# A change to a kernel

A Trainium2 kernel in Tile for eight cores. Each change is traced through the code before it is run; then its result is given, and at the end why.

## The inputs

From the reference program:

~~~python
D_MODEL = 1024
BATCH = 1
SEQ = 1024
DEPTH = 2
MIX_WIDTH = D_MODEL
ATT_WIDTH = MIX_WIDTH // 2
FOURIER_WIDTH = MIX_WIDTH - ATT_WIDTH
N_HEADS = 8
HEAD_DIM = ATT_WIDTH // (2 * N_HEADS)
V_HEAD_DIM = 2 * HEAD_DIM
N_FGROUPS = 4
FGROUP_DIM = FOURIER_WIDTH // N_FGROUPS
IN_COLS = 3 * ATT_WIDTH + FOURIER_WIDTH
D_FF = ((8 * D_MODEL + 3 * 256 - 1) // (3 * 256)) * 256
Q_BLOCK = 128
LN_EPS = 1e-5
SUBLN_EPS = 1e-5
ALPHA = (2.0 * DEPTH) ** 0.25
BETA = (8.0 * DEPTH) ** -0.25
LAMBDA_STD = 0.1
kernel_name = 'hymba_diffattn_fnet_deepnorm_encoder'
_drawn_inputs = setup_float32
def setup_float32(seed: int = 0) -> dict:
    key = jax.random.key(0)
    ks = jax.random.split(key, 16)
    f32 = jnp.float32
    nrm = lambda k, shape: jax.random.normal(k, shape, f32)
    return {
        'x': nrm(ks[0], (BATCH, SEQ, D_MODEL)),
        'ln_in_g': 1.0 + 0.01 * nrm(ks[1], (D_MODEL,)),
        'ln_in_b': 0.01 * nrm(ks[2], (D_MODEL,)),
        'w_in': nrm(ks[3], (DEPTH, D_MODEL, IN_COLS)) * D_MODEL ** -0.5,
        'lam_params': LAMBDA_STD * nrm(ks[4], (DEPTH, 4, HEAD_DIM)),
        'subln_g': 1.0 + 0.01 * nrm(ks[5], (DEPTH, V_HEAD_DIM)),
        'w_f': nrm(ks[6], (DEPTH, N_FGROUPS, FGROUP_DIM, FGROUP_DIM)) * FGROUP_DIM ** -0.5,
        'b_f': 0.01 * nrm(ks[7], (DEPTH, FOURIER_WIDTH)),
        'w_o': nrm(ks[8], (DEPTH, MIX_WIDTH, D_MODEL)) * (MIX_WIDTH ** -0.5 * BETA),
        'ln1_g': 1.0 + 0.01 * nrm(ks[9], (DEPTH, D_MODEL)),
        'ln1_b': 0.01 * nrm(ks[10], (DEPTH, D_MODEL)),
        'w_gu': nrm(ks[11], (DEPTH, D_MODEL, 2 * D_FF)) * D_MODEL ** -0.5,
        'w_down': nrm(ks[12], (DEPTH, D_FF, D_MODEL)) * (D_FF ** -0.5 * BETA),
        'ln2_g': 1.0 + 0.01 * nrm(ks[13], (DEPTH, D_MODEL)),
        'ln2_b': 0.01 * nrm(ks[14], (DEPTH, D_MODEL)),
    }
def setup_float32(seed=0):
    import zlib
    import numpy as np
    out = dict(_drawn_inputs(seed))
    spreads = {}
    factors = {'ln_in_g': 4.741,
     'ln_in_b': 2.824,
     'lam_params': 4.736,
     'subln_g': 35.763,
     'b_f': 33.919,
     'ln1_g': 3.685,
     'ln1_b': 3.479,
     'ln2_g': 3.815,
     'ln2_b': 3.603}
    for name, (base, spread) in spreads.items():
        noise = np.random.default_rng([zlib.crc32(name.encode()), seed]).standard_normal(out[name].shape)
        drawn = base * np.exp(spread * noise) if base else spread * noise
        out[name] = __import__('jax').numpy.asarray(drawn.astype(out[name].dtype))
    for name, factor in factors.items():
        out[name] = (out[name] * factor).astype(out[name].dtype)
    return out
def setup_inputs():
    return {k: jnp.asarray(v).astype(jnp.bfloat16) for k, v in setup_float32(0).items()}
~~~

## The kernel

This version passes the check below.

~~~python
import math
import numpy as np
import concourse.bass as bass
from concourse import mybir
BF = mybir.dt.bfloat16
H = mybir.dt.float16
F = mybir.dt.float32
FR = mybir.dt.float32r
AF = mybir.ActivationFunctionType
OP = mybir.AluOpType
AX = mybir.AxisListType
GROUPS = [list(range(8))]
ALPHA = (2.0 * 2) ** 0.25
EPS = 1e-5
NB = 12
def input_shard_spec():
    eight = ("core_a", "core_b", "hbm")
    return {
        "x": (None, eight, None),
        "w_f": (None, ("core_a", "core_b"), None, "hbm"),
        "b_f": (None, eight),
    }
def _tables():
    n = np.arange(1024)
    tt = np.arange(512).reshape(256, 2).T.reshape(512)
    ang = 2 * np.pi * ((np.outer(n[:512], tt)) % 1024) / 1024
    cs = np.stack([np.cos(ang) / 32, np.sin(ang) / 32])
    cs = cs.reshape(2, 4, 128, 512).transpose(2, 0, 1, 3).reshape(128, 2 * 4 * 512)
    m = np.arange(128)
    ang = 2 * np.pi * ((np.outer(m, m)) % 128) / 128
    cc = np.stack([np.cos(ang), np.sin(ang)]).transpose(1, 0, 2).reshape(128, 256) / math.sqrt(128)
    alt = np.where(n % 2 == 0, 1.0, -1.0).reshape(8, 128).T / 32
    ident = np.eye(128)
    small = np.concatenate([cc, ident, alt], 1).astype(np.float16)
    slopes = 2.0 ** -np.arange(1, 9)
    aug = np.zeros((8, 3, 2, 1024), np.float32)
    for c in range(8):
        s = slopes[c]
        aug[c, 0, 0] = s * n
        aug[c, 0, 1] = 1
        aug[c, 1, 0] = -1
        aug[c, 1, 1] = s * n
        aug[c, 2, 0] = 1
        aug[c, 2, 1] = -s * n
    d = -2.0 * np.maximum(m[None, :] - m[:, None], 0)
    diag = np.stack([s * d for s in slopes]).astype(np.float16)
    return cs.astype(np.float16), small, aug, diag, ident.astype(np.float32)
def kernel(tc, ins, outs):
    nc = tc.nc
    V, S, G, T = nc.vector, nc.scalar, nc.gpsimd, nc.tensor
    cs_np, small_np, aug_np, diag_np, ident_np = _tables()
    cs_d = nc.inline_tensor(cs_np, name="cs_tab")
    small_d = nc.inline_tensor(small_np, name="small_tab")
    aug_d = nc.inline_tensor(aug_np, name="aug_tab")
    diag_d = nc.inline_tensor(diag_np, name="diag_tab")
    ident_d = nc.inline_tensor(ident_np, name="ident_tab")
    pid = nc.scalar.partition_id()
    from contextlib import ExitStack, contextmanager
    with ExitStack() as es:
        cp = es.enter_context(tc.sbuf_pool(name="const", bufs=1))
        wp = es.enter_context(tc.sbuf_pool(name="wring", bufs=NB))
        ap = es.enter_context(tc.sbuf_pool(name="acts", bufs=1))
        tp = es.enter_context(tc.sbuf_pool(name="tmp", bufs=3))
        pp = es.enter_context(tc.psum_pool(name="psc", bufs=1))
        cur = [None]
        def bank(pool, tag, bufs, dt=F, cols=512):
            return pool.tile([128, cols], dt, tag=tag, bufs=bufs, name="ps" + tag)
        def bA():
            return bank(cur[0], "A", 3)
        def bB():
            return bank(cur[0], "B", 3)
        def bS():
            return bank(cur[0], "S", 3, F, 1024)
        def bC():
            return bank(pp, "C", 2)
        def bCh():
            return bank(pp, "C", 2, H, 1024)
        def phase(name):
            @contextmanager
            def f():
                with tc.psum_pool(name=name, bufs=1) as p:
                    cur[0] = p
                    yield
                cur[0] = None
            return f()
        pieces = {}
        gate = [None]
        def gated(d):
            if gate[0] is not None:
                tc.add_manual_dep(d.ins, gate[0].ins.name, mybir.DependencyInfo(mybir.DependencyClass.Sync, mybir.DependencyReason.DATA), reason="gate")
            return d
        def dma(out, in_):
            return gated(nc.sync.dma_start(out=out, in_=in_))
        def wtile(key):
            t = wp.tile([128, 4096], BF, tag="w", name="w")
            pieces[key] = t
            return t
        def load_in(l, half, q):
            w = ins["w_in"][l].rearrange("(k p) n -> p k n", p=128)
            c0 = 1024 if half == "vu" else 0
            t = wtile((l, half, q))
            dma(out=t[:].rearrange("p (k n) -> p k n", k=4), in_=w[:, 4 * q:4 * q + 4, c0:c0 + 1024])
        def load_o(l):
            wa = ins["w_o"][l, 0:512].rearrange("(r p) n -> p r n", p=64)
            wf = ins["w_o"][l, 512:1024].rearrange("(r p) n -> p r n", p=64)
            for q in range(2):
                t = wtile((l, "o", q))
                tv = t[:].rearrange("p (k n) -> p k n", k=4)
                dma(out=tv[0:64], in_=wa[:, 4 * q:4 * q + 4, :])
                dma(out=tv[64:128], in_=wf[:, 4 * q:4 * q + 4, :])
        def load_ffn(l):
            wg = ins["w_gu"][l].rearrange("(k p) n -> p k n", p=128)
            wd = ins["w_down"][l].rearrange("(k p) n -> p k n", p=128)
            for i in range(6):
                for j in (2 * i, 2 * i + 1):
                    if j < 11:
                        t = wtile((l, "gu", j))
                        tv = t[:].rearrange("p (k n) -> p k n", k=8)
                        dma(out=tv[:, :, 0:256], in_=wg[:, :, 256 * j:256 * j + 256])
                        dma(out=tv[:, :, 256:512], in_=wg[:, :, 2816 + 256 * j:2816 + 256 * j + 256])
                t = wtile((l, "dn", i))
                n = min(4, 22 - 4 * i)
                dma(out=t[:, 0:n * 1024].rearrange("p (k n) -> p k n", k=n), in_=wd[:, 4 * i:4 * i + n, :])
        bc = {}
        bcsrc = {"in_g": ins["ln_in_g"][:], "in_b": ins["ln_in_b"][:]}
        for l in range(2):
            for n in ("ln1_g", "ln1_b", "ln2_g", "ln2_b"):
                bcsrc[f"{n}{l}"] = ins[n][l]
        def load_bc(*keys):
            for key in keys:
                t = ap.tile([128, 1024], BF, tag="bc", bufs=4, name="bc")
                dma(out=t[:], in_=bcsrc[key].unsqueeze(0).to_broadcast([128, 1024]))
                bc[key] = t
        xt = cp.tile([128, 1024], BF, name="xt")
        nc.sync.dma_start(out=xt[:], in_=ins["x"][0])
        load_bc("in_g", "in_b")
        load_in(0, "qk", 0)
        ident32 = cp.tile([128, 128], F, name="ident32")
        nc.scalar.dma_start(out=ident32[:], in_=ident_d[:, :])
        QK3 = cp.tile([128, 3, 1024], FR, name="QK3")
        Q, KL, KR = QK3[:, 0, :], QK3[:, 1, :], QK3[:, 2, :]
        for b in (32, 96):
            nc.scalar.dma_start(out=QK3[b:b + 2].bitcast(F), in_=aug_d[bass.ds(pid, 1)].rearrange("o i r n -> (o r) i n"))
        load_in(0, "qk", 1)
        D = cp.tile([128, 128], H, name="D")
        nc.scalar.dma_start(out=D[:], in_=diag_d[bass.ds(pid, 1)].rearrange("o r n -> (o r) n"))
        load_in(0, "vu", 0)
        load_in(0, "vu", 1)
        small = cp.tile([128, 392], H, name="small")
        nc.sync.dma_start(out=small[:], in_=small_d[:, :])
        lamt = cp.tile([128, 256], BF, name="lamt")
        nc.sync.dma_start(out=lamt[:], in_=ins["lam_params"].rearrange("l a d -> (l a d)").unsqueeze(0).to_broadcast([128, 256]))
        wf_sb = cp.tile([128, 2, 64], BF, name="wf_sb")
        nc.sync.dma_start(out=wf_sb[:], in_=ins["w_f"].rearrange("l o c d -> c (l o) d"))
        prow = cp.tile([32, 128], BF, name="prow")
        G.memset(prow[:], 0.0)
        nc.sync.dma_start(out=prow[0:2, 0:64], in_=ins["subln_g"][:, :])
        nc.sync.dma_start(out=prow[0:2, 64:128], in_=ins["b_f"][:, :])
        nc.sync.dma_start(out=prow[2:4, 0:64], in_=ins["b_f"][:, :])
        CS = cp.tile([128, 2, 4, 512], H, name="CS")
        ident16 = small[:, 256:384]
        cch = small[:, 0:256].rearrange("p (a c) -> p a c", a=2)
        alt = small[:, 384:392]
        nhalf = cp.tile([128, 8], F, name="nhalf")
        G.memset(nhalf[:], -0.5)
        aident = cp.tile([128, 128], F, name="aident")
        G.tensor_scalar(out=aident[:], in0=ident32[:], scalar1=ALPHA, scalar2=None, op0=OP.mult)
        v_sb = cp.tile([128, 8, 64], H, name="v_sb")
        u_sb = cp.tile([128, 8, 128], H, name="u_sb")
        mixR = cp.tile([128, 8, 128], H, name="mixR")
        qsc = cp.tile([128, 1], F, name="qsc")
        V.memset(qsc[0:64, :], 32.0 ** -0.5)
        V.memset(qsc[64:128, :], 1.0)
        HALF = (slice(0, 512), slice(512, 1024))
        def ln_begin(zh, g):
            st = tp.tile([128, 2, 6], F, name="st")
            for i in range(2):
                V.bn_stats(out=st[:, i, :], in_=zh[i])
            mv = tp.tile([128, 2], F, name="mv")
            V.bn_aggr(out=mv[:], in_=st[:])
            ve = tp.tile([128, 1], F, name="ve")
            V.tensor_scalar(out=ve[:], in0=mv[:, 1:2], scalar1=EPS, scalar2=None, op0=OP.add)
            rs = tp.tile([128, 1], F, name="rs")
            G.tensor_tensor(out=rs[:], in0=ve[:], in1=nhalf[:, 0:1], op=OP.pow)
            A = ap.tile([128, 1024], F, name="A")
            for i in range(2):
                V.scalar_tensor_tensor(out=A[:, HALF[i]], in0=zh[i], scalar=mv[:, 0:1], in1=bc[g][:, HALF[i]], op0=OP.subtract, op1=OP.mult)
            return A, rs
        def ln_end(out, A, rs, b, i):
            V.scalar_tensor_tensor(out=out[:, HALF[i]], in0=A[:, HALF[i]], scalar=rs[:], in1=bc[b][:, HALF[i]], op0=OP.mult, op1=OP.add)
        def to_inproj(zh, g, b):
            A, rs = ln_begin(zh, g)
            hres = ap.tile([128, 1024], F, tag="hres", bufs=2, name="hres")
            hi = ap.tile([128, 8, 128], H, name="hi")
            lo = ap.tile([128, 8, 128], H, name="lo")
            pss = []
            for i in range(2):
                ln_end(hres, A, rs, b, i)
                ps = bB()
                pss.append(ps)
                for k in range(4):
                    kt = 4 * i + k
                    T.transpose(ps[:, 128 * k:128 * k + 128], hres[:, 128 * kt:128 * kt + 128], ident32[:])
                S.activation(hi[:, 4 * i:4 * i + 4, :].rearrange("p k r -> p (k r)"), ps[:], AF.Copy)
            for i in range(2):
                V.tensor_tensor(
                    out=lo[:, 4 * i:4 * i + 4, :].rearrange("p k r -> p (k r)"),
                    in0=pss[i][:],
                    in1=hi[:, 4 * i:4 * i + 4, :].rearrange("p k r -> p (k r)"),
                    op=OP.subtract,
                )
            return hi, lo, hres
        def inproj(l, hi, lo):
            qk = ap.tile([128, 8, 128], FR, name="qk")
            banks = [bA(), bA()]
            for half in range(2):
                w = pieces[(l, "qk", half)][:].rearrange("p (k n) -> p k n", k=4)
                for x, src in enumerate((hi, lo)):
                    for s in range(8):
                        p = banks[s // 4]
                        o = 128 * (s % 4)
                        for k in range(4):
                            for side in range(2):
                                T.matmul(
                                    p[64 * side:64 * side + 64, o:o + 128],
                                    lhsT=w[:, k, 512 * side + 64 * s:512 * side + 64 * s + 64],
                                    rhs=src[:, 4 * half + k, :],
                                    start=(half == 0 and x == 0 and s % 4 == 0 and k == 0),
                                    stop=(half == 1 and x == 1 and s % 4 == 3 and k == 3),
                                    skip_group_check=True,
                                )
            S.activation(qk[:, 0:4, :].rearrange("p s r -> p (s r)"), banks[0][:], AF.Copy, scale=qsc[:])
            V.tensor_scalar(out=qk[:, 4:8, :].rearrange("p s r -> p (s r)"), in0=banks[1][:], scalar1=qsc[:], scalar2=None, op0=OP.mult)
            pat = "R p S f -> S p R f"
            v3 = lambda t, b: t[b:b + 32, :].rearrange("p (r f) -> p r f", r=8)
            with tc.collective(replica_groups=GROUPS, shared_outs=[v_sb[:], u_sb[:], QK3[:]], sems=3) as cc:
                n = [0, 0]
                for m, dst, p0 in ((0, Q, 0), (0, KL, 64), (1, KR, 64)):
                    for c in range(2):
                        n[m] += cc.remote_dma_broadcast_einops(v3(dst, 64 * c), qk[p0 + 32 * c:p0 + 32 * c + 32], remote_sem=cc.sems[m], rearrange=pat)
                trig = cc.last_trigger
                if l == 0:
                    gate[0] = trig
                    for a in range(2):
                        dma(out=CS[:, a].rearrange("p k n -> p (k n)"), in_=cs_d[:, 2048 * a:2048 * a + 2048])
                    gate[0] = None
                pv, pu = bB(), bB()
                for kt in range(8):
                    w = pieces[(l, "vu", kt // 4)][:].rearrange("p (k n) -> p k n", k=4)
                    for i, p in enumerate((pv, pu)):
                        T.matmul(p[:], lhsT=hi[:, kt, :], rhs=w[:, kt % 4, 512 * i:512 * i + 512], start=kt == 0, stop=kt == 7)
                vs = ap.tile([128, 8, 64], H, name="vs")
                us = ap.tile([128, 8, 128], H, name="us")
                usv = us[:].rearrange("p (g h) c -> p g h c", h=2)
                puv = pu[:].rearrange("p (g c) -> p g c", g=4)
                S.activation(usv[:, :, 0, :], puv, AF.Copy)
                V.tensor_copy(vs[:], pv[:].rearrange("p (s d) -> p s d", s=8))
                G.tensor_copy(usv[:, :, 1, :], usv[:, :, 0, :])
                cc.wait_inc(cc.sems[0], n[0], acquire=[QK3[:, 0:2]])
                m = cc.remote_dma_broadcast_einops(v_sb[:], vs[:], remote_sem=cc.sems[2], rearrange=pat)
                m += cc.remote_dma_broadcast_einops(u_sb[:], us[:], remote_sem=cc.sems[2], rearrange=pat)
                trig = cc.last_trigger
                cc.wait_inc(cc.sems[1], n[1], acquire=[QK3[:, 2:3]])
                cc.wait_inc(cc.sems[2], m, acquire=[v_sb[:], u_sb[:]])
            return trig
        def fourier_weights(l):
            ab = ap.tile([128, 2, 128], H, tag="ab", bufs=2, name="ab")
            ps = bC()
            for i in range(2):
                T.matmul(ps[:, 64 * i:64 * i + 64], lhsT=cch[:, i, :], rhs=wf_sb[:, l, :], start=True, stop=True)
            for i in range(2):
                V.tensor_copy(ab[:, 0, 64 * i:64 * i + 64], ps[:, 0:64])
                V.tensor_scalar(out=ab[:, 1, 64 * i:64 * i + 64], in0=ps[:, 64:128], scalar1=2.0 * i - 1, scalar2=None, op0=OP.mult)
            return ab
        def attention(l, ab, mixT):
            st = {}
            def fourier_g():
                uf = ap.tile([128, 2, 4, 128], H, name="uf")
                V.tensor_tensor(out=uf[:, 0], in0=u_sb[:, 0:4, :], in1=u_sb[:, 4:8, :], op=OP.add)
                V.tensor_tensor(out=uf[:, 1], in0=u_sb[:, 0:4, :], in1=u_sb[:, 4:8, :], op=OP.subtract)
                g = ap.tile([128, 2, 512], H, name="g")
                g5 = tp.tile([128, 1], H, name="g5")
                for a in range(2):
                    pg = bC()
                    for e in range(2):
                        for kt in range(4):
                            o = 256 * e
                            T.matmul(pg[:, o:o + 256], lhsT=uf[:, e, kt, :], rhs=CS[:, a, kt, 256 * e:256 * e + 256], start=e == 0 and kt == 0, stop=e == 1 and kt == 3, skip_group_check=True)
                    if a == 0:
                        S.activation(g[:, a, :], pg[:], AF.Copy)
                    else:
                        V.tensor_copy(g[:, a, :], pg[:])
                p5 = bC()
                for kt in range(4):
                    T.matmul(p5[:, 0:1], lhsT=uf[:, 0, kt, :], rhs=alt[:, kt:kt + 1], start=kt == 0, stop=kt == 3)
                V.tensor_copy(g5[:], p5[:, 0:1])
                st["g"] = g, g5, p5
            def fourier_y():
                g, g5, p6 = st["g"]
                py = bC()
                for a in range(2):
                    T.matmul(py[:], lhsT=ab[:, a, :], rhs=g[:, a, :], start=a == 0, stop=a == 1)
                T.matmul(p6[:, 1:2], lhsT=ab[:, 0, :], rhs=g5[:], start=True, stop=True)
                b0, b1 = pT[0:64, 2 + l:3 + l], pT[64:128, l:l + 1]
                m = mixT[64:128].rearrange("p s r -> p (s r)")
                S.activation(m[:, 0:512].rearrange("p (j e) -> p e j", e=2), py[0:64, :].rearrange("p (e j) -> p e j", e=2), AF.Identity, bias=b0)
                V.tensor_scalar(out=m[:, 1022:512:-2], in0=py[64:128, 1:256], scalar1=b1, scalar2=None, op0=OP.add)
                V.tensor_scalar(out=m[:, 1023:512:-2], in0=py[64:128, 256:512], scalar1=b1, scalar2=None, op0=OP.add)
                S.activation(m[:, 512:513], p6[64:128, 1:2], AF.Identity, bias=b1)
            def scores(t):
                bs = [bS(), bS()]
                q = slice(128 * t, 128 * t + 128)
                for c in range(2):
                    T.matmul(bs[c][:, q], lhsT=ident16, rhs=D[:], start=True, stop=False, skip_group_check=True)
                for h in range(2):
                    lo_, hi_, mid = 512 * h, 512 * h + 512, 128 * t + 128
                    seg = []
                    if mid > lo_:
                        seg.append((KL, lo_, min(hi_, mid)))
                    if mid < hi_:
                        seg.append((KR, max(lo_, mid), hi_))
                    for i, (kk, a, b) in enumerate(seg):
                        for c in range(2):
                            T.matmul(
                                bs[c][:, a:b],
                                lhsT=Q[64 * c:64 * c + 34, q],
                                rhs=kk[64 * c:64 * c + 34, a:b],
                                start=i == 0 and t // 4 != h,
                                stop=i == len(seg) - 1,
                                skip_group_check=True,
                            )
                st["s", t] = bs
            def soft(t, c):
                if c == 0:
                    st["p", t] = ap.tile([128, 2, 1024], H, tag="P", bufs=3, name="P")
                    st["nm", t] = tp.tile([128, 2], F, name="nm")
                    st["l", t] = tp.tile([128, 2], F, name="l")
                bs, nm, ls = st["s", t], st["nm", t], st["l", t]
                V.tensor_reduce(out=nm[:, c:c + 1], in_=bs[c][:], axis=AX.X, op=OP.max, negate=True)
                S.activation(st["p", t][:, c, :], bs[c][:], AF.Exp, bias=nm[:, c:c + 1], accum_out=ls[:, c:c + 1])
            def coef(t, c):
                ls = st["l", t]
                dg = tp.tile([128, 128], H, name=f"dg{c}")
                if c == 0:
                    G.tensor_scalar(out=dg[:], in0=ident16, scalar1=ls[:, 0:1], scalar2=neglam[:, l:l + 1], op0=OP.mult, op1=OP.mult)
                    st["dg", t] = [None, dg]
                    return
                G.tensor_scalar(out=dg[:], in0=ident16, scalar1=ls[:, 1:2], scalar2=None, op0=OP.mult)
                st["dg", t][0] = dg
                p = tp.tile([128, 1], F, name="lp")
                G.tensor_scalar(out=p[:], in0=ls[:, 0:1], scalar1=ls[:, 1:2], scalar2=None, op0=OP.mult)
                e = tp.tile([128, 1], F, name="e")
                G.tensor_scalar(out=e[:], in0=p[:], scalar1=p[:], scalar2=EPS, op0=OP.mult, op1=OP.mult)
                st["e", t] = e
            def at(t, half):
                if half == 0:
                    st["a", t] = ap.tile([128, 8, 128], H, tag="AT", bufs=2, name="AT")
                P = st["p", t]
                ps = bC()
                for k in range(4):
                    kt = 4 * half + k
                    for c in range(2):
                        T.matmul(ps[:, 128 * k:128 * k + 128], lhsT=P[:, c, 128 * kt:128 * kt + 128], rhs=st["dg", t][c][:], start=k == 0 and c == 0, stop=k == 3 and c == 1, skip_group_check=True)
                out = st["a", t][:, 4 * half:4 * half + 4, :].rearrange("p k q -> p (k q)")
                if half == 0:
                    S.activation(out, ps[:], AF.Copy)
                else:
                    V.tensor_copy(out, ps[:])
            def pv(t):
                ps = bC()
                for kt in range(8):
                    T.matmul(ps[:, 0:64], lhsT=st["a", t][:, kt, :], rhs=v_sb[:, kt, :], start=kt == 0, stop=kt == 7)
                o = tp.tile([128, 64], F, name="o")
                S.activation(o[:], ps[:, 0:64], AF.Copy)
                ss = tp.tile([128, 1], F, name="ss")
                junk = tp.tile([128, 64], F, name="junk")
                S.activation(junk[:], ps[:, 0:64], AF.Square, accum_out=ss[:])
                ve = tp.tile([128, 1], F, name="ve2")
                G.tensor_scalar(out=ve[:], in0=ss[:], scalar1=1.0 / 64, scalar2=st["e", t][:], op0=OP.mult, op1=OP.add)
                rs = tp.tile([128, 1], F, name="rs2")
                G.tensor_tensor(out=rs[:], in0=ve[:], in1=nhalf[:, 0:1], op=OP.pow)
                if t % 2 == 1:
                    st["on", t // 2] = tp.tile([128, 2, 64], H, name="on")
                G.tensor_scalar(out=st["on", t // 2][:, t % 2, :], in0=o[:], scalar1=rs[:], scalar2=None, op0=OP.mult)
            def oT(j):
                ps = bCh()
                for t in range(2):
                    T.transpose(ps[0:64, 128 * t:128 * t + 128], st["on", j][:, t, :], ident16)
                S.activation(mixT[0:64, 2 * j:2 * j + 2, :].rearrange("p s r -> p (s r)"), ps[0:64, 0:256], AF.Copy, scale=gsub[:, l:l + 1])
            E = mybir.EngineType
            with tc.manual_schedule(engines={E.PE, E.Activation, E.DVE}):
                for n in range(11):
                    t = 7 - n
                    if n < 8:
                        scores(t)
                    if n == 3:
                        fourier_y()
                    if n >= 4 and n % 2 == 0:
                        oT(t // 2 + 2)
                    if 0 <= n - 2 < 8:
                        pv(t + 2)
                    if n < 8:
                        soft(t, 0)
                        coef(t, 0)
                    if 0 <= n - 1 < 8:
                        at(t + 1, 0)
                    if n < 8:
                        soft(t, 1)
                        coef(t, 1)
                    if 0 <= n - 1 < 8:
                        at(t + 1, 1)
                    if n == 2:
                        fourier_g()
        def oproj(l, hres, mixT):
            pat = "R p S f -> S p R f"
            zb = [bB(), bB()]
            for half in range(2):
                T.matmul(zb[half][:], lhsT=aident[:], rhs=hres[:, HALF[half]], start=True, stop=False)
            with tc.collective(replica_groups=GROUPS, shared_outs=[mixR[:]], sems=1) as cc:
                n = cc.remote_dma_broadcast_einops(mixR[64:128], mixT[64:128], remote_sem=cc.sems[0], rearrange=pat)
                n += cc.remote_dma_broadcast_einops(mixR[0:64], mixT[0:64], remote_sem=cc.sems[0], rearrange=pat)
                cc.wait_inc(cc.sems[0], n, acquire=[mixR[:]])
            for half in range(2):
                for r in range(8):
                    w = pieces[(l, "o", r // 4)][:].rearrange("p (k n) -> p k n", k=4)
                    T.matmul(zb[half][:], lhsT=mixR[:, r, :], rhs=w[:, r % 4, HALF[half]], start=False, stop=r == 7)
            return [z[:] for z in zb]
        def ffn(l, zh):
            A, rs = ln_begin(zh, f"ln1_g{l}")
            t16 = ap.tile([128, 1024], H, name="t16")
            h1T = ap.tile([128, 8, 128], H, name="h1T")
            for i in range(2):
                ln_end(t16, A, rs, f"ln1_b{l}", i)
                ps = bCh()
                for k in range(4):
                    kt = 4 * i + k
                    T.transpose(ps[:, 128 * k:128 * k + 128], t16[:, 128 * kt:128 * kt + 128], ident16)
                out = h1T[:, 4 * i:4 * i + 4, :].rearrange("p k r -> p (k r)")
                if i == 0:
                    S.activation(out, ps[:, 0:512], AF.Copy)
                else:
                    V.tensor_copy(out, ps[:, 0:512])
            hres = ap.tile([128, 1024], F, tag="hres", bufs=2, name="hres")
            for i in range(2):
                ln_end(hres, A, rs, f"ln1_b{l}", i)
            acc = [bB(), bB()]
            def gu(j):
                p = bA()
                w = pieces[(l, "gu", j)][:].rearrange("p (k n) -> p k n", k=8)
                for kt in range(8):
                    T.matmul(p[:], lhsT=h1T[:, kt, :], rhs=w[:, kt, :], start=kt == 0, stop=kt == 7)
                th = tp.tile([128, 256], F, name="th")
                S.activation(th[:], p[:, 0:256], AF.Tanh, scale=0.5)
                x1 = tp.tile([128, 256], F, name="x1")
                V.scalar_tensor_tensor(out=x1[:], in0=th[:], scalar=1.0, in1=p[:, 0:256], op0=OP.add, op1=OP.mult)
                act = tp.tile([128, 256], H, name="act")
                V.scalar_tensor_tensor(out=act[:], in0=x1[:], scalar=0.5, in1=p[:, 256:512], op0=OP.mult, op1=OP.mult)
                return act
            def tr(j):
                ps = bCh()
                for i in range(2):
                    T.transpose(ps[:, 128 * i:128 * i + 128], acts[j][:, 128 * i:128 * i + 128], ident16)
                aT = tp.tile([128, 256], H, name="aT")
                S.activation(aT[:], ps[:, 0:256], AF.Copy)
                aTs[j] = aT
            def down(j, halves=(0, 1)):
                for i in range(2):
                    kt = 2 * j + i
                    w = pieces[(l, "dn", kt // 4)][:].rearrange("p (k n) -> p k n", k=4)
                    for half in halves:
                        T.matmul(acc[half][:], lhsT=aTs[j][:, 128 * i:128 * i + 128], rhs=w[:, kt % 4, HALF[half]], start=kt == 0, stop=kt == 21)
            acts, aTs = {}, {}
            zs = ap.tile([128, 1024], F, tag="zs", bufs=1, name="zs")
            with tc.manual_schedule(engines={mybir.EngineType.PE}):
                for j in range(11):
                    acts[j] = gu(j)
                    if j >= 1:
                        tr(j - 1)
                    if 2 <= j < 10:
                        down(j - 2)
                down(8, (0,))
                down(9, (0,))
                tr(10)
                down(8, (1,))
                down(10, (0,))
                down(9, (1,))
                down(10, (1,))
            for i in range(2):
                V.scalar_tensor_tensor(out=zs[:, HALF[i]], in0=hres[:, HALF[i]], scalar=ALPHA, in1=acc[i][:], op0=OP.mult, op1=OP.add)
            return [zs[:, HALF[0]], zs[:, HALF[1]]]
        es2 = ExitStack()
        es2.enter_context(phase("pin"))
        hi, lo, hres = to_inproj([xt[:, HALF[0]], xt[:, HALF[1]]], "in_g", "in_b")
        for l in range(2):
            gate[0] = inproj(l, hi, lo)
            load_bc(f"ln1_g{l}", f"ln1_b{l}", f"ln2_g{l}", f"ln2_b{l}")
            load_o(l)
            load_ffn(l)
            gate[0] = None
            if l == 0:
                for half, q in (("qk", 0), ("qk", 1), ("vu", 0), ("vu", 1)):
                    load_in(1, half, q)
                prow32 = cp.tile([32, 128], F, name="prow32")
                G.tensor_copy(prow32[:], prow[:])
                pps = bC()
                T.transpose(pps[:, 0:32], prow32[:], ident32[0:32, 0:32])
                pT = cp.tile([128, 32], F, name="pT")
                V.tensor_copy(pT[:], pps[:, 0:32])
                lsum = cp.tile([128, 4], F, name="lsum")
                lprod = cp.tile([128, 4, 32], F, name="lprod")
                lv = lamt[:].rearrange("p (m k d) -> p m k d", m=4, k=2)
                V.tensor_tensor(out=lprod[:], in0=lv[:, :, 0, :], in1=lv[:, :, 1, :], op=OP.mult)
                V.tensor_reduce(out=lsum[:], in_=lprod[:], axis=AX.X, op=OP.add)
                lexp = cp.tile([128, 2, 2], F, name="lexp")
                S.activation(lexp[:].rearrange("p a b -> p (a b)"), lsum[:], AF.Exp)
                neglam = cp.tile([128, 2], F, name="neglam")
                V.tensor_tensor(out=neglam[:], in0=lexp[:, :, 1], in1=lexp[:, :, 0], op=OP.subtract)
                gsub = cp.tile([64, 2], F, name="gsub")
                for k in range(2):
                    li = 0.8 - 0.6 * math.exp(-0.3 * k)
                    V.tensor_scalar(out=neglam[:, k:k + 1], in0=neglam[:, k:k + 1], scalar1=-li, scalar2=None, op0=OP.add)
                    V.tensor_scalar(out=gsub[:, k:k + 1], in0=pT[0:64, k:k + 1], scalar1=1.0 - li, scalar2=None, op0=OP.mult)
                abs_ = [fourier_weights(k) for k in range(2)]
            mixT = ap.tile([128, 8, 128], H, name="mixT")
            es2.close()
            with phase("patt"):
                attention(l, abs_[l], mixT)
            es2.enter_context(phase("pmm"))
            zh = ffn(l, oproj(l, hres, mixT))
            if l == 0:
                hi, lo, hres = to_inproj(zh, "ln2_g0", "ln2_b0")
        A, rs = ln_begin(zh, "ln2_g1")
        es2.close()
        yo = ap.tile([128, 1024], BF, name="yo")
        ov = outs[0][0].rearrange("(r p) f -> p r f", p=128)
        evs = [wp.tile([128, 4096], BF, tag="w", name="w") for _ in range(2)]
        evs = [t[:].rearrange("p (r f) -> p r f", r=8) for t in evs]
        with tc.collective(replica_groups=GROUPS, shared_outs=evs, sems=2) as cc:
            for h in range(2):
                ln_end(yo, A, rs, "ln2_b1", h)
                n = cc.remote_dma_broadcast_einops(evs[h], yo[:, HALF[h]], remote_sem=cc.sems[h], repeat="R p f -> S p R f")
                cc.wait_inc(cc.sems[h], n, acquire=[evs[h]])
                nc.sync.dma_start(out=ov[:, :, HALF[h]], in_=evs[h])
~~~

## The check

Each version is built for the chip and then run in the instruction-level simulator with its race detector on. The run must end, and the outputs must be finite and agree with the reference within bounds. A version can fail by a data race, a semaphore race, a deadlock, NaN or inf, wrong values, a read of memory that it has not written, or a refusal by the build. The simulator fills memory that was never written with NaN and refuses most reads of bytes that still belong to an earlier tile. Tile gives a tile its slot at its first write; tiles of one tag take their slots in the order in which the code first writes them, while other ready work may be reordered; a deadlock over slots is found when the kernel is built. The race detector takes semaphore waits and drains, with what follows from them, as order. Queue order serves between TensorE's matmuls and transposes, except in the row-tile case below; on another engine it does not order a compute instruction's write after an earlier compute instruction's read, whatever the distance. It also counts as data races, when nothing orders them, two engines on one PSUM bank and 32-partition quadrant, reads included; two matmuls from different row tiles of one tiling mode into one bank and quadrant; and two Pool instructions in which different Q7 cores both read or both write the same 16 partitions, the cores being counted from each operand's start partition. A wait on an engine's compute instruction covers its earlier compute instructions. Most reads of SBUF or PSUM bytes last written under another tensor's name are refused, padding included.

## Change 1, to the kernel above

~~~diff
--- before.py
+++ after.py
@@ -108,19 +108,23 @@
                 tv = t[:].rearrange("p (k n) -> p k n", k=4)
                 dma(out=tv[0:64], in_=wa[:, 4 * q:4 * q + 4, :])
                 dma(out=tv[64:128], in_=wf[:, 4 * q:4 * q + 4, :])
-        def load_ffn(l):
+        def load_ffn(l, k0, k1):
+            seq = []
             wg = ins["w_gu"][l].rearrange("(k p) n -> p k n", p=128)
             wd = ins["w_down"][l].rearrange("(k p) n -> p k n", p=128)
-            for i in range(6):
-                for j in (2 * i, 2 * i + 1):
-                    if j < 11:
-                        t = wtile((l, "gu", j))
-                        tv = t[:].rearrange("p (k n) -> p k n", k=8)
-                        dma(out=tv[:, :, 0:256], in_=wg[:, :, 256 * j:256 * j + 256])
-                        dma(out=tv[:, :, 256:512], in_=wg[:, :, 2816 + 256 * j:2816 + 256 * j + 256])
+            def gu(j):
+                t = wtile((l, "gu", j))
+                tv = t[:].rearrange("p (k n) -> p k n", k=8)
+                dma(out=tv[:, :, 0:256], in_=wg[:, :, 256 * j:256 * j + 256])
+                dma(out=tv[:, :, 256:512], in_=wg[:, :, 2816 + 256 * j:2816 + 256 * j + 256])
+            def dn(i):
                 t = wtile((l, "dn", i))
                 n = min(4, 22 - 4 * i)
                 dma(out=t[:, 0:n * 1024].rearrange("p (k n) -> p k n", k=n), in_=wd[:, 4 * i:4 * i + n, :])
+            for i in range(6):
+                seq += [(gu, j) for j in (2 * i, 2 * i + 1) if j < 11] + [(dn, i)]
+            for f, i in seq[k0:k1]:
+                f(i)
         bc = {}
         bcsrc = {"in_g": ins["ln_in_g"][:], "in_b": ins["ln_in_b"][:]}
         for l in range(2):
@@ -274,44 +278,48 @@
             return ab
         def attention(l, ab, mixT):
             st = {}
-            def fourier_g():
-                uf = ap.tile([128, 2, 4, 128], H, name="uf")
-                V.tensor_tensor(out=uf[:, 0], in0=u_sb[:, 0:4, :], in1=u_sb[:, 4:8, :], op=OP.add)
-                V.tensor_tensor(out=uf[:, 1], in0=u_sb[:, 0:4, :], in1=u_sb[:, 4:8, :], op=OP.subtract)
-                g = ap.tile([128, 2, 512], H, name="g")
-                g5 = tp.tile([128, 1], H, name="g5")
-                for a in range(2):
-                    pg = bC()
-                    for e in range(2):
-                        for kt in range(4):
-                            o = 256 * e
-                            T.matmul(pg[:, o:o + 256], lhsT=uf[:, e, kt, :], rhs=CS[:, a, kt, 256 * e:256 * e + 256], start=e == 0 and kt == 0, stop=e == 1 and kt == 3, skip_group_check=True)
-                    if a == 0:
-                        S.activation(g[:, a, :], pg[:], AF.Copy)
-                    else:
-                        V.tensor_copy(g[:, a, :], pg[:])
+            def fourier_g(a):
+                if a == 0:
+                    uf = ap.tile([128, 2, 4, 128], H, name="uf")
+                    V.tensor_tensor(out=uf[:, 0], in0=u_sb[:, 0:4, :], in1=u_sb[:, 4:8, :], op=OP.add)
+                    V.tensor_tensor(out=uf[:, 1], in0=u_sb[:, 0:4, :], in1=u_sb[:, 4:8, :], op=OP.subtract)
+                    st["uf"] = uf
+                    st["g"] = ap.tile([128, 2, 512], H, name="g"), tp.tile([128, 1], H, name="g5")
+                uf = st["uf"]
+                g, g5 = st["g"]
+                pg = bS()
+                for e in range(2):
+                    for kt in range(4):
+                        o = 256 * e
+                        T.matmul(pg[:, o:o + 256], lhsT=uf[:, e, kt, :], rhs=CS[:, a, kt, 256 * e:256 * e + 256], start=e == 0 and kt == 0, stop=e == 1 and kt == 3, skip_group_check=True)
+                if a == 0:
+                    S.activation(g[:, a, :], pg[:, 0:512], AF.Copy)
+                    return
                 p5 = bC()
                 for kt in range(4):
                     T.matmul(p5[:, 0:1], lhsT=uf[:, 0, kt, :], rhs=alt[:, kt:kt + 1], start=kt == 0, stop=kt == 3)
+                V.tensor_copy(g[:, a, :], pg[:, 0:512])
                 V.tensor_copy(g5[:], p5[:, 0:1])
-                st["g"] = g, g5, p5
+                st["p5"] = p5
             def fourier_y():
-                g, g5, p6 = st["g"]
-                py = bC()
+                g, g5 = st["g"]
+                p6 = st["p5"]
+                py = bS()
                 for a in range(2):
-                    T.matmul(py[:], lhsT=ab[:, a, :], rhs=g[:, a, :], start=a == 0, stop=a == 1)
+                    T.matmul(py[:, 0:512], lhsT=ab[:, a, :], rhs=g[:, a, :], start=a == 0, stop=a == 1)
                 T.matmul(p6[:, 1:2], lhsT=ab[:, 0, :], rhs=g5[:], start=True, stop=True)
                 b0, b1 = pT[0:64, 2 + l:3 + l], pT[64:128, l:l + 1]
                 m = mixT[64:128].rearrange("p s r -> p (s r)")
-                S.activation(m[:, 0:512].rearrange("p (j e) -> p e j", e=2), py[0:64, :].rearrange("p (e j) -> p e j", e=2), AF.Identity, bias=b0)
+                S.activation(m[:, 0:512].rearrange("p (j e) -> p e j", e=2), py[0:64, 0:512].rearrange("p (e j) -> p e j", e=2), AF.Identity, bias=b0)
                 V.tensor_scalar(out=m[:, 1022:512:-2], in0=py[64:128, 1:256], scalar1=b1, scalar2=None, op0=OP.add)
                 V.tensor_scalar(out=m[:, 1023:512:-2], in0=py[64:128, 256:512], scalar1=b1, scalar2=None, op0=OP.add)
-                S.activation(m[:, 512:513], p6[64:128, 1:2], AF.Identity, bias=b1)
-            def scores(t):
-                bs = [bS(), bS()]
+                V.tensor_scalar(out=m[:, 512:513], in0=p6[64:128, 1:2], scalar1=b1, scalar2=None, op0=OP.add)
+            def scores(t, c):
+                ps = bS()
+                st["s", t, c] = ps
                 q = slice(128 * t, 128 * t + 128)
-                for c in range(2):
-                    T.matmul(bs[c][:, q], lhsT=ident16, rhs=D[:], start=True, stop=False, skip_group_check=True)
+                r = slice(64 * c, 64 * c + 34)
+                T.matmul(ps[:, q], lhsT=ident16, rhs=D[:], start=True, stop=False, skip_group_check=True)
                 for h in range(2):
                     lo_, hi_, mid = 512 * h, 512 * h + 512, 128 * t + 128
                     seg = []
@@ -320,24 +328,15 @@
                     if mid < hi_:
                         seg.append((KR, max(lo_, mid), hi_))
                     for i, (kk, a, b) in enumerate(seg):
-                        for c in range(2):
-                            T.matmul(
-                                bs[c][:, a:b],
-                                lhsT=Q[64 * c:64 * c + 34, q],
-                                rhs=kk[64 * c:64 * c + 34, a:b],
-                                start=i == 0 and t // 4 != h,
-                                stop=i == len(seg) - 1,
-                                skip_group_check=True,
-                            )
-                st["s", t] = bs
+                        T.matmul(ps[:, a:b], lhsT=Q[r, q], rhs=kk[r, a:b], start=i == 0 and t // 4 != h, stop=i == len(seg) - 1, skip_group_check=True)
             def soft(t, c):
                 if c == 0:
                     st["p", t] = ap.tile([128, 2, 1024], H, tag="P", bufs=3, name="P")
                     st["nm", t] = tp.tile([128, 2], F, name="nm")
                     st["l", t] = tp.tile([128, 2], F, name="l")
-                bs, nm, ls = st["s", t], st["nm", t], st["l", t]
-                V.tensor_reduce(out=nm[:, c:c + 1], in_=bs[c][:], axis=AX.X, op=OP.max, negate=True)
-                S.activation(st["p", t][:, c, :], bs[c][:], AF.Exp, bias=nm[:, c:c + 1], accum_out=ls[:, c:c + 1])
+                ps, nm, ls = st["s", t, c], st["nm", t], st["l", t]
+                V.tensor_reduce(out=nm[:, c:c + 1], in_=ps[:], axis=AX.X, op=OP.max, negate=True)
+                S.activation(st["p", t][:, c, :], ps[:], AF.Exp, bias=nm[:, c:c + 1], accum_out=ls[:, c:c + 1])
             def coef(t, c):
                 ls = st["l", t]
                 dg = tp.tile([128, 128], H, name=f"dg{c}")
@@ -371,7 +370,7 @@
                 for kt in range(8):
                     T.matmul(ps[:, 0:64], lhsT=st["a", t][:, kt, :], rhs=v_sb[:, kt, :], start=kt == 0, stop=kt == 7)
                 o = tp.tile([128, 64], F, name="o")
-                S.activation(o[:], ps[:, 0:64], AF.Copy)
+                V.tensor_copy(o[:], ps[:, 0:64])
                 ss = tp.tile([128, 1], F, name="ss")
                 junk = tp.tile([128, 64], F, name="junk")
                 S.activation(junk[:], ps[:, 0:64], AF.Square, accum_out=ss[:])
@@ -389,19 +388,17 @@
                 S.activation(mixT[0:64, 2 * j:2 * j + 2, :].rearrange("p s r -> p (s r)"), ps[0:64, 0:256], AF.Copy, scale=gsub[:, l:l + 1])
             E = mybir.EngineType
             with tc.manual_schedule(engines={E.PE, E.Activation, E.DVE}):
-                for n in range(11):
+                scores(7, 0)
+                scores(7, 1)
+                for n in range(10):
                     t = 7 - n
-                    if n < 8:
-                        scores(t)
-                    if n == 3:
-                        fourier_y()
-                    if n >= 4 and n % 2 == 0:
-                        oT(t // 2 + 2)
                     if 0 <= n - 2 < 8:
                         pv(t + 2)
                     if n < 8:
                         soft(t, 0)
                         coef(t, 0)
+                    if n < 7:
+                        scores(t - 1, 0)
                     if 0 <= n - 1 < 8:
                         at(t + 1, 0)
                     if n < 8:
@@ -409,8 +406,16 @@
                         coef(t, 1)
                     if 0 <= n - 1 < 8:
                         at(t + 1, 1)
-                    if n == 2:
-                        fourier_g()
+                    if n < 7:
+                        scores(t - 1, 1)
+                    if n in (5, 7, 9):
+                        oT((t + 3) // 2)
+                    if n == 7:
+                        fourier_g(0)
+                        fourier_g(1)
+                    if n == 8:
+                        fourier_y()
+                oT(0)
         def oproj(l, hres, mixT):
             pat = "R p S f -> S p R f"
             zb = [bB(), bB()]
@@ -419,12 +424,13 @@
             with tc.collective(replica_groups=GROUPS, shared_outs=[mixR[:]], sems=1) as cc:
                 n = cc.remote_dma_broadcast_einops(mixR[64:128], mixT[64:128], remote_sem=cc.sems[0], rearrange=pat)
                 n += cc.remote_dma_broadcast_einops(mixR[0:64], mixT[0:64], remote_sem=cc.sems[0], rearrange=pat)
+                trig = cc.last_trigger
                 cc.wait_inc(cc.sems[0], n, acquire=[mixR[:]])
             for half in range(2):
                 for r in range(8):
                     w = pieces[(l, "o", r // 4)][:].rearrange("p (k n) -> p k n", k=4)
                     T.matmul(zb[half][:], lhsT=mixR[:, r, :], rhs=w[:, r % 4, HALF[half]], start=False, stop=r == 7)
-            return [z[:] for z in zb]
+            return [z[:] for z in zb], trig
         def ffn(l, zh):
             A, rs = ln_begin(zh, f"ln1_g{l}")
             t16 = ap.tile([128, 1024], H, name="t16")
@@ -495,11 +501,9 @@
             gate[0] = inproj(l, hi, lo)
             load_bc(f"ln1_g{l}", f"ln1_b{l}", f"ln2_g{l}", f"ln2_b{l}")
             load_o(l)
-            load_ffn(l)
+            load_ffn(l, 0, 7)
             gate[0] = None
             if l == 0:
-                for half, q in (("qk", 0), ("qk", 1), ("vu", 0), ("vu", 1)):
-                    load_in(1, half, q)
                 prow32 = cp.tile([32, 128], F, name="prow32")
                 G.tensor_copy(prow32[:], prow[:])
                 pps = bC()
@@ -526,7 +530,13 @@
             with phase("patt"):
                 attention(l, abs_[l], mixT)
             es2.enter_context(phase("pmm"))
-            zh = ffn(l, oproj(l, hres, mixT))
+            zh, gate[0] = oproj(l, hres, mixT)
+            load_ffn(l, 7, 17)
+            if l == 0:
+                for half, q in (("qk", 0), ("qk", 1), ("vu", 0), ("vu", 1)):
+                    load_in(1, half, q)
+            gate[0] = None
+            zh = ffn(l, zh)
             if l == 0:
                 hi, lo, hres = to_inproj(zh, "ln2_g0", "ln2_b0")
         A, rs = ln_begin(zh, "ln2_g1")
~~~

### Trace

1. The diff, hunk by hunk.
 - `load_ffn(l, k0, k1)`: a 17-entry list of (gu, dn) loads, of which a slice runs. It touches tag "w" (12 slots).
 - `fourier_g(a)`: split in two; `pg` moves from tag C to tag S.
 - `fourier_y`: `py` moves to S; the last mixT column moves from ScalarE to VectorE.
 - `scores(t, c)`: one component per call, one S tile (two banks) each; `soft` reads `st["s", t, c]`.
 - `pv`: the copy to `o` moves to VectorE.
 - Main loop: 10 trips, scores prefetched, new places for `oT`, `fourier_g`, `fourier_y`, and an `oT(0)` after the loop.
 - `oproj` also returns its trigger; `load_ffn(l, 7, 17)` and `load_in(1, ...)` move behind it.

2. Load order and slots of "w". The list is gu0, gu1, dn0, gu2, gu3, dn1, gu4, then gu5, dn2, and so on: 11 gu + 6 dn = 17. In layer 0 the tiles are 4 (in) + 2 (o) + 7 = 13 before attention. The thirteenth needs a slot of the in-projection weights, whose readers in `inproj` come earlier. After `oproj`, ten more and then four more follow, numbers 14 to 27. They reuse in, o, gu and dn slots whose last readers are in-projection, out-projection or earlier FFN matmuls. Each FFN matmul needs only loads ahead of those still waiting, so no cycle forms. All 17 keys exist before `ffn` reads `pieces`.

3. The gate. `zh, gate[0] = oproj(l, hres, mixT)` unpacks the new pair, and `trig = cc.last_trigger` sits inside the collective as in `inproj`. The trigger depends on mixT, and the gated loads come after it. mixT needs none of those loads, so there is no cycle.

4. PSUM space in "patt". S is 3 × 4 KiB = 6 banks and C is 2 banks: 8 in all, exactly the memory. No A or B tile is used inside attention.

5. `scores` flags. For t=7, c=0: `ident16`×D starts the bank of columns 896:1024 and clears its bits. h=0 has one segment, KL 0:512, with start true in the other bank. h=1 has KL 512:1024 without start: it overwrites 512:896, where bits are clear, and adds on 896:1024. For t=3, D is in bank 0 and h=1 has one KR segment with start. For t=0, KL 0:128 adds onto D and KR 128:512 overwrites. The Trainium skill's PSUM page states this per-column overwrite or add. The values are those intended.

6. S ring. scores(7,0) and (7,1) take two slots; at n=0 scores(6,0) takes the third, and scores(6,1) takes the slot freed by soft(7,0). At n=1, scores(5,0) follows soft(6,0), and soft(7,1) has already freed a slot. At n=7 there are no scores; both `pg` tiles come after soft(0,1), and `py` is the third S request. Each waits only on readers placed earlier.

7. C ring across n=7 and n=8. `p5` is first written in `fourier_g(1)` and stays live until `fourier_y`'s reads of `p6`. Between them pv(1), at(0,0) and at(0,1) each ask for C. Could this block? With allocation from the free slots, those three go through the remaining slot in turn, each with its readers (`o` copy, Square, AT copies) placed before the next need. Only a strict rotation would make at(0,0) wait for `p5`; slots come from a free pool, so this closes with some remaining doubt.

8. Engine moves. `V.tensor_scalar(out=m[:, 512:513], in0=p6[64:128, 1:2], ...)` has one PSUM input, an fp16 SBUF output and b1 on partitions 64:128: legal. The VectorE copy to `o` and the ScalarE Square read one bank; Tile serializes same-bank pairs of two engines. `py` is read at 0:64 by ScalarE and 64:128 by VectorE, likewise tracked.

9. Small rings. `e(t)` is read by pv two trips later, with 3 slots: at n, e(t) reuses the slot of e(t+3), read at n-1. AT with 2 slots: at(t+1,0) at n follows pv(t+2) and reuses a tile already read at n-1. Both fit.

10. `oT` indices, with t = 7 - n. pv(7) runs at n=2, pv(6) at 3, pv(5) at 4, pv(4) at 5, and pv(0) at n=9. The line is `if n in (5, 7, 9): oT((t + 3) // 2)`.
 - n=5: t=2, 5//2 = 2.
 - n=7: t=0, 3//2 = 1.
 - n=9: t=-2, 1//2 = 0.
 Then `oT(0)` runs once more. Does any other call reach j=3? The old `oT(t // 2 + 2)` gave 3, 2, 1, 0 at n=4, 6, 8, 10, and it is removed. Calls now are 2, 1, 0, 0, so oT(3) never happens.

11. Consequence. `oT(j)` writes `mixT[0:64, 2*j:2*j+2, :]`. The calls write sections 0 to 5. Does `fourier_y` cover 6 and 7? It writes only `mixT[64:128]`. So `mixT[0:64, 6:8, :]`, 64 partitions × 512 bytes, has no writer in layer 0.

12. Reader: `cc.remote_dma_broadcast_einops(mixR[0:64], mixT[0:64], ...)` reads all 8 sections. The unwritten bytes are NaN-filled. The other calls are sound: on[2] is complete at n=5, on[1] at n=7, on[0] at n=9, and the second oT(0) rewrites equal values.

13. Ranking. The missing oT(3) is certain on every schedule and is met in layer 0 at the `oproj` send. The `p5` slot question is only possible and rests on allocator behaviour. No race was found on the way. The forecast is a read of never-written mixT bytes.

Verdict before the run: it reads memory that it has not written, or goes out of bounds (chance of passing: 3 in 100).

### Result

The version read memory that it had not written, or went out of bounds.

~~~text
concourse.bass_interp.WorkerFailure: Worker process crashed during simulation: 1 (exit code 1)
Worker 1 raised RuntimeError: Attempt to read data for sbuf tensor mixT_556 (id: 60) accessed memory that's uninitialized
~~~

## Trying a fix

Steps 10 to 12 found this. The message's mixT_556 is the layer's mixT tile, read at the oproj send; the never-written part is mixT[0:64, 6:8, :], which oT(3) should have filled. The index (t + 3) // 2 runs one pair low, so the calls have to be 3, 2, 1, 0.

~~~diff
--- before.py
+++ after.py
@@ -410,5 +410,5 @@
                         scores(t - 1, 1)
                     if n in (5, 7, 9):
-                        oT((t + 3) // 2)
+                        oT((t + 4) // 2)
                     if n == 7:
                         fourier_g(0)
~~~

With t = 2, 0, -2 the calls become oT(3), oT(2), oT(1), and oT(0) ends the list, so every section of mixT[0:64] is written once. Pairs on[3], on[2], on[1] are complete at n=3, 5, 7. The three on slots suffice: on[0] starts at n=8, after oT(3) at n=5. The count of C tiles is unchanged, and the build accepted them. Layer 1 and the moved loads, not yet proven by a finished run, carry the remaining risk. Chance of passing: 90 in 100.

The patched version passed the check.

The run confirms the remapped calls and the cause: the refused read is gone, and both layers finish with values inside the bounds (not run on a chip). It cures the fault, adds no order and gives up no part of the change. The prefetched scores and the moved loads passed only in this one configuration, so no hunk of the change is proven alone.

## Why change 1 failed

What decides the case is that every byte a `rearrange=` broadcast like this one reads needs an earlier writer; the rule comes from the message and the check's text. Before the change `oT(t // 2 + 2)` at n=4, 6, 8, 10 gave 3, 2, 1, 0 and so covered the send. By the code a chip would be harmed: stale bytes would stand in for the attention output of positions 768 to 1023 (not run).

The trace in hindsight. Steps 10 to 12 decided it and hold. Step 7 names the right requests: `pv(1)`, `at(0, 0)` and `at(0, 1)` at n=8 are the only ones for C between `p5`'s first write and `fourier_y`, and `oT(0)` comes after it, at n=9 in the failing version. It left the free-pool reading in some doubt; the patched version keeps the same number and order of C requests and passed, so that doubt closes. Step 9 stands: e(t+3) and AT(t+3) are both read by pv(t+3) at n-1. Step 1 is loose in "the last mixT column": it is column 512 of the flattened mixT, only the last one in the code of `fourier_y`.

To carry over. When a change moves calls to other trips of a software-pipelined loop and rewrites their index arithmetic, list the arguments for every trip and check that together they cover every slice that later code reads, a send included.
